# A change to a kernel

A Trainium2 kernel in raw Bass. Each change is traced through the code before it is run; then its result is given, and at the end why.

## The inputs

From the reference program:

~~~python
D_MODEL = 1024
BATCH = 1
SEQ = 256
DEPTH = 2
PLE_DIM = 256
DIFF_HEADS = 8
DIFF_HEAD_DIM = 64
DIFF_V_DIM = 2 * DIFF_HEAD_DIM
MLA_HEADS = 8
MLA_Q_RANK = 384
MLA_KV_RANK = 256
MLA_NOPE_DIM = 64
MLA_ROPE_DIM = 32
MLA_V_DIM = 64
ROPE_THETA = 10000.0
REL_BUCKETS = 32
REL_MAX_DIST = 128
DENSE_FF = 2816
N_EXPERTS = 8
TOP_K = 2
EXPERT_FF = 3584
EXPERT_BLOCK = 128
Q_BLOCK = 128
EPS = 1e-5
DEEPNORM_ALPHA = (2.0 * DEPTH) ** 0.25
DEEPNORM_BETA = (8.0 * DEPTH) ** -0.25
N_DENSE = (DEPTH + 1) // 2
N_MOE = DEPTH // 2
DIFF_Q_COLS = DIFF_HEADS * 2 * DIFF_HEAD_DIM
DIFF_K_COLS = DIFF_HEADS * 2 * DIFF_HEAD_DIM
DIFF_V_COLS = DIFF_HEADS * DIFF_V_DIM
GATE_COLS = 2 * D_MODEL
IN_SIZES = (DIFF_Q_COLS, DIFF_K_COLS, DIFF_V_COLS, MLA_Q_RANK, MLA_KV_RANK, MLA_ROPE_DIM, GATE_COLS)
IN_SPLIT_IDX = [sum(IN_SIZES[:j + 1]) for j in range(len(IN_SIZES) - 1)]
IN_COLS = sum(IN_SIZES)
GRID_W = 64
EPS_2 = 1e-6
A_HEADS = 8
A_KV_HEADS = 2
A_HEAD_DIM = 64
A_BLOCK = 128
def setup_inputs(seed=0):
    out = dict(first_inputs(seed))
    for name, value in second_inputs(seed + 1).items():
        if name != "x":
            out[name + "_2"] = value
    return out
def setup_inputs(seed=0):
    import zlib
    import numpy as np
    out = dict(_drawn_inputs(seed))
    spreads = {}
    factors = {'b_gate': 4.847,
     'diff_subln_g': 3.43,
     'mla_q_norm_g': 4.995,
     'mla_kv_norm_g': 7.088,
     'q_norm_g_2': 8.0,
     'k_norm_g_2': 8.0}
    for name, (base, spread) in spreads.items():
        noise = np.random.default_rng([zlib.crc32(name.encode()), seed]).standard_normal(out[name].shape)
        drawn = base * np.exp(spread * noise) if base else spread * noise
        out[name] = jnp.asarray(drawn.astype(out[name].dtype))
    for name, factor in factors.items():
        out[name] = (out[name] * factor).astype(out[name].dtype)
    return out
~~~

## The kernel

This version passes the check below. Parts that the changes do not touch are left out, as marked.

~~~python
import math
from contextlib import ExitStack
from dataclasses import dataclass
import concourse.bass as bass
from concourse import mybir
from concourse.alu_op_type import AluOpType as ALU
F32 = mybir.dt.float32
F32R = mybir.dt.float32r
I32 = mybir.dt.int32
I16 = mybir.dt.int16
ACT = mybir.ActivationFunctionType
AX = mybir.AxisListType
# ... lines 13 to 20 left out
JOINT = {("wo", 0, 1): "m0", ("wo", 1, 1): "m1", ("wo2", 0, 1): "f20", ("wo2", 1, 1): "f21", ("dn", 0, 1): "n1",
         ("dn", 1, 1): "out"}
# ... lines 23 to 44 left out
    def at(self, *key):
        if self.known is None:
            return None, 0
        return self.known[key]
    def counted(self):
        self.known, self.found, self.n = self.found, {}, {}
class Memory:
# ... lines 52 to 73 left out
    def first(self, t, hl, c):
# ... lines 75 to 77 left out
        with ExitStack() as c0:
# ... lines 79 to 81 left out
            with ExitStack() as c1:
# ... lines 83 to 105 left out
                self.w, self.wT = t("w", [128, 2, 384], F32, c1), t("wT", [128, 2, 384], F32, c1)
# ... lines 107 to 113 left out
        with ExitStack() as c0:
            self.y0 = t("y", [128, 2, 1024], F32, c0)
            with ExitStack() as c1:
                self.hT = hl("hT", [128, 22, 256], c1)
# ... lines 118 to 130 left out
    def moe(self, t, hl, c):
# ... lines 132 to 135 left out
        with ExitStack() as c0:
            self.gate, self.mask = t("gate", [128, 2, 8], F32, c0), t("mask", [128, 2, 8], F32, c0)
            self.pos, self.cnt = t("pos", [128, 2, 8], F32, c0), t("cnt", [1, 8], I32, c0)
            with ExitStack() as c1:
                self.lgt, self.rv = t("lgt", [128, 2, 8], F32, c1), t("rv", [128, 8], F32, c1)
                self.ky, self.oh = t("ky", [128, 2, 8], F32, c1), t("oh", [128, 2, 2, 8], F32, c1)
                self.mm, self.kx = t("mm", [128, 2, 2], F32, c1), t("kx", [128, 2], F32, c1)
                self.g12, self.tri = t("g12", [128, 3, 2], F32, c1), t("tri", [128, 2, 128], F32, c1)
            with ExitStack() as c1:
                self.fg1, self.fb1 = t("fg", [128, 1024], F32, c1), t("fb", [128, 1024], F32, c1)
            self.xs, self.iota = hl("xs", [128, 2, 1024], c0), t("iota", [128, 256], I16, c0)
            self.sel, self.selg = t("sel", [128, 2, 256], F32R, c0), t("selg", [128, 2, 256], F32, c0)
            self.selgT = t("selgT", [128, 2, 256], F32, c0)
            self.hTe, self.hb = hl("hTe", [128, 28, 256], c0), t("hb", [128, 2, 2, 512], F32, c0)
    def second(self, t, hl, c):
        with ExitStack() as c0:
            self.gm, self.odn = t("gm", [128, 4, 2, 512], F32, c0), t("odn", [128, 2, 8, 64], F32, c0)
            with ExitStack() as c1:
                self.bd = t("bd", [128, 2, 32], F32, c1)
                self.qkv = t("qkv", [128, 3, 2, 512], F32, c1)
                self.mk, self.ng = t("mk", [128, 16, 64], F32, c1), t("ng", [128, 64], F32, c1)
                with ExitStack() as c2:
                    self.grid(t, hl, c2)
                with ExitStack() as c2:
                    self.delta(t, c2)
            self.md, self.obT3 = t("md", [128, 2, 1024], F32, c0), hl("obT2", [128, 4, 256], c0)
            self.mT2 = hl("mT2", [128, 8, 256], c0)
        self.hT2 = hl("hT2", [128, 22, 256], c)
        self.cwf, self.sgf = t("cwf", [128, 44, 3], F32, c), t("sgf", [128, 4, 256], F32, c)
        self.ci = [t("ci0", [128, 4, 258], F32, c)]
        with ExitStack() as c0:
            self.gn, self.hrm = t("gn", [128, 1024], F32, c0), t("hrm", [128, 2, 1024], F32, c0)
        self.ci += [t("ci1", [128, 4, 258], F32, c)]
        self.co = [t(f"co{k}", [128, 4, 256], F32, c) for k in range(2)]
    def grid(self, t, hl, c):
        self.ob2 = t("ob2", [128, 2, 512], F32, c)
        self.sqd = t("sqd", [128, 16, 64], F32, c)
        self.sgd = self.sqd[:, :, :].rearrange("p (c k) n -> p c (k n)", c=4)
        with ExitStack() as c1:
            self.qk, self.sqa = t("qka", [128, 2, 10, 64], F32, c1), t("sqa", [128, 4, 320], F32, c1)
            self.gr, self.gg = t("gr", [128, 2, 2, 32], F32, c1), t("gga", [128, 2, 64], F32, c1)
            self.va = t("va", [128, 2, 2, 64], F32, c1)
            self.cw, self.cin = t("cw", [128, 12, 5], F32, c1), [t(f"cin{k}", [128, 4, 260], F32, c1) for k in range(2)]
            self.cv = t("cv", [128, 4, 256], F32, c1)
            self.al, self.sp = t("al", [128, 2, 16], F32, c1), t("sp", [128, 2, 16], F32, c1)
            self.kk2 = t("kk2", [128, 2, 2, 2, 64], F32, c1)
            self.qT2, self.kT2 = t("qT2", [128, 4, 256], F32, c1), t("kT2", [128, 2, 256], F32, c1)
            self.sg_, self.pT2 = t("sg_", [128, 2, 2, 512], F32, c1), t("pT2", [128, 2, 2, 512], F32, c1)
            self.mxg, self.smg = t("mxg", [128, 2, 4], F32, c1), t("smg", [128, 2, 4], F32, c1)
        self.oaT2 = hl("oaT2", [128, 4, 256], c)
    def delta(self, t, c):
# ... lines 187 to 199 stand in the diff
        self.split = None
        if form == "b":
            self.units = [(W, 0, kt, n0 + c, min(256, w - c)) for c in range(0, w, 256)]
        else:
            self.units = [(W, k, min(4, kt - k), n0, w) for k in range(0, kt, 4)]
class Plan:
    def __init__(self, a, m, lead=True):
        self.a, self.m, self.slot, self.gemms, self.order = a, m, {}, {}, []
        for i in range(2):
            self.mixer(i)
            self.ffn(i)
        for l in range(2):
            self.mixer2(l)
            self.ffn2(l)
        self.units, self.unit, self.end = [], {}, []
        held = set(JOINT.values())
        for step in self.order:
            late = step[0] in ("ln", "rms", "out") and step[1] in held
            if step[0] == "u":
                self.unit[step[1:]] = len(self.units)
                self.units.append(self.gemms[step[1]].units[step[2]])
                late = step[1] in JOINT and step[2] == len(self.gemms[step[1]].units) - 1
            self.end.append(len(self.units) + (step[0] == "soon") - late)
        self.split = {g.split for g in self.gemms.values()}
    def gemm(self, key, *args):
        self.gemms[key] = Gemm(*args)
        return [("u", key, j) for j in range(len(self.gemms[key].units))]
    def mixer(self, i):
        a, m = self.a, self.m
        W = a["w_in"][i]
        xt = [("xT", "x0", 4)] if i == 0 else [("xT", "f0", 1)]
        job = []
        for nm, n0 in (("q", 0), ("k", 1024)):
            for cb in range(2):
                job += self.gemm((nm, i, cb), "qkv", m.xT, W, "b", 8, n0 + 512 * cb, 512, xt)
        for cb in range(2):
            job += self.gemm(("v", i, cb), "qkv", m.xT, W, "a", 8, 2048 + 512 * cb, 512, xt)
        o = self.order
        far, bias = lambda *n: [("far", k) for k in n], lambda *n: [("bias", k) for k in n]
        cq = self.gemm(("cq", i), "mla", m.xT, W, "a", 8, 3072, 384, xt)
        ck = self.gemm(("ck", i), "mla", m.xT, W, "a", 8, 3456, 288, xt)
        uq = self.gemm(("uq", i, 0), "mla", m.cqT, a["w_uq"][i], "a", 3, 0, 512, [("cqT", i)])
        uq += self.gemm(("uq", i, 1), "mla", m.cqT, a["w_uq"][i], "a", 3, 512, 256, [("cqT", i)])
        ukv = self.gemm(("ukv", i, 0), "mla", m.ckT, a["w_ukv"][i], "a", 2, 0, 512, [("ckT", i)])
        ukv += self.gemm(("ukv", i, 1), "mla", m.ckT, a["w_ukv"][i], "a", 2, 512, 512, [("ckT", i)])
        if i == 1:
            self.gemms["cq", i].split = "f0"
        if i == 0:
            o += [("embed",)] + job[0:2] + [("tables",)] + job[2:4] + far(0, 1) + cq[0:1] + bias(0) + far(2) + [("angles",)] + cq[1:]
            o += bias(1) + far(3) + ck[0:1] + bias(2) + far(4) + ck[1:] + [("lnorm", i)]
            for k in range(3, 6):
# ... lines 251 to 253 left out
                o += [u] + bias(7 + k) + (far(9 + k) if k < 3 else [])
            o += bias(11) + [("rope", i)] + job[4:6] + [("qTm", i)]
            rest = job[6:]
        else:
            o += cq + ck + [("lnorm", i)] + job[0:2] + [("cT", i)] + job[2:3] + uq + ukv
            o += [("rope", i)] + job[3:5] + [("qTm", i)]
            rest = job[5:]
        o += [("ms", i, 0)]
        for hp in range(4):
            if hp < 3:
                o += [("ms", i, hp + 1)]
            if hp == 3:
                o += [("ds", i, 0)]
            n = len(rest) > 4 - hp
            o += rest[0:1] + [("mt", i, hp)] + rest[1:1 + n] + [("mp", i, hp)]
            del rest[0:1 + n]
        o += rest
        o += [("dstart", i)]
        job = []
        for cb in (2, 3, 0, 1):
            job += self.gemm(("g", i, cb), "gate", m.xT, W, "a", 8, 3744 + 512 * cb, 512, xt)
        for cb in range(2):
            job += self.gemm(("bo", i, cb), "gate", m.obT, a["w_branch_mla"][i], "a", 4, 512 * cb, 512, [("obT", i)])
        o += [("ds", i, 1), ("dw", i, 0)] + job[0:1]
        for h in range(8):
            if h < 7:
                o += [("dw", i, h + 1)]
            o += [("soon",)]
            if h:
                o += [("dp", i, h - 1)]
            o += [("dt", i, h)]
            if h < 6:
                o += [("ds", i, h + 2)]
            if h == 6:
                o += [("gates", i, 1)]
            if h < 7:
                o += job[h + 1:h + 2]
        o += [("dp", i, 7), ("dnorm", i)] + job[8:] + [("gates", i, 0)]
        o += [("oaT", i, 0), ("oaT", i, 4)]
        for cb in range(2):
            o += self.gemm(("bd", i, cb), "merge", m.oaT, a["w_branch_diff"][i], "a", 8, 512 * cb, 512,
                           [("oaT", i, 0), ("oaT", i, 4)])
        o += [("mT", i, 0), ("mT", i, 1)]
        for cb in range(2):
            o += self.gemm(("wo", i, cb), "merge", m.mT, a["w_out"][i], "a", 8, 512 * cb, 512,
                           [("mT", i, 0), ("mT", i, 1)])
        o += [("ln", f"m{i}")]
    def ffn(self, i):
        a, m, o = self.a, self.m, self.order
        xt = [("xT", f"m{i}", 1)]
        if i == 0:
            for cb in range(6):
# ... lines 306 to 312 stand in the diff
        for cb in range(2):
            o += self.gemm(("pg", i, cb), "ple", m.xT, a["w_ple_gate"][i], "a", 8, 512 * cb, 512, xt)
            o += self.gemm(("pp", i, cb), "ple", m.pTe if i == 0 else m.pTe1, a["w_ple_proj"][i], "a", 2, 512 * cb, 512,
                           [("pT", i)])
        if i == 1:
            self.moe(xt)
        o += [("ln", f"f{i}")]
    def moe(self, xt):
        a, m, o = self.a, self.m, self.order
        o += self.gemm(("rt",), "route", m.xT, a["router_w"][0], "a", 8, 0, 8, xt)
        o += [("route",), ("select", 0), ("gather", 0)]
        for ex in range(8):
            W1, W3, W2 = a["expert_w1"][0, ex], a["expert_w3"][0, ex], a["expert_w2"][0, ex]
            xg = [("xg", ex, half, d0) for half in range(2) for d0 in (0, 4)]
            o += [("gains",)] if ex == 7 else []
            o += [("begin", ex), ("turn", ex)]
            for cb in range(7):
                o += self.gemm(("e1", ex, cb), "moe", m.xT, W1, "m", 8, 512 * cb, 512, xg)
                if cb > 0:
                    o += [("across", ex, cb - 1)]
                o += self.gemm(("e3", ex, cb), "moe", m.xT, W3, "m", 8, 512 * cb, 512, xg)
                if cb == 5 and ex < 7:
                    o += [("select", ex + 1)]
            if ex < 7:
                o += [("gather", ex + 1)]
            o += [("across", ex, 6)]
            for cb in range(2):
                o += self.gemm(("e2", ex, cb), "moe", m.hTe, W2, "m", 28, 512 * cb, 512,
                               [("hTe", ex, c) for c in range(7)])
                if cb == 1:
                    o += [("scatter", ex, 0)]
            o += [("scatter", ex, 1), ("finish", ex)]
    def mixer2(self, l):
        a, m, o = self.a, self.m, self.order
        W = a["w_in_2"][l]
        o += [("rms", f"n{l}")]
        xt = [("xT", f"n{l}", 1)]
        din = []
        for j in range(3):
            din.append(self.gemm(("dc", l, j), "conv", m.xT, W, "b", 8, 768 + 512 * j, 512, xt))
        z = self.gemm(("z", l), "conv", m.xT, W, "a", 8, 2336, 512, xt)
        bd = self.gemm(("bd2", l), "conv", m.xT, W, "a", 8, 2304, 32, xt)
        job = []
        for col in range(4):
            job += self.gemm(("gm", l, col), "gate", m.xT, W, "a", 8, 2848 + 512 * col, 512, xt)
        o += [("cstart", l)]
        o += self.gemm(("qa", l), "grid", m.xT, W, "a", 8, 0, 512, xt)
        self.gemms["qa", l].split = f"n{l}"
        o += self.gemm(("ka", l), "grid", m.xT, W, "a", 8, 512, 256, xt)
# ... lines 362 to 377 stand in the diff
        o += [("mdT", l, 0), ("mdT", l, 1)]
        for cb in range(2):
            o += self.gemm(("wo2", l, cb), "merge2", m.mT2, a["w_out_2"][l], "a", 8, 512 * cb, 512,
                           [("mdT", l, 0), ("mdT", l, 1)])
    def delta(self, l, fill):
        o = self.order
        o += [("dd", l)]
        for t in range(2):
            o += [("kq", l, t), ("de", l, t, 0), ("de", l, t, 1), ("gram", l, t)]
        o += fill[0:1]
        for t in range(2):
            o += [("qkT", l, t, 0), ("qkT", l, t, 1)]
        o += fill[1:2]
        for step in range(2):
            K = [(l, step, d) for d in range(2)]
            o += [("t0",) + k for k in K]
            for k in range(1, 6):
                o += [("lq", k) + c for c in K]
                if step == 1 and k < 3:
                    o += [("s1", l, 0, d, k - 1) for d in range(2)]
                o += [("lu", k) + c for c in K]
                if step == 1 and k < 3:
                    o += [("s2", l, 0, d, k - 1) for d in range(2)]
            o += [("du",) + k for k in K]
        for n in range(2):
            o += [("s1", l, 1, d, n) for d in range(2)] + [("s2", l, 1, d, n) for d in range(2)]
        o += [("dend", l)] + fill[2:]
    def ffn2(self, l):
        a, m, o = self.a, self.m, self.order
        o += [("rms", f"f2{l}"), ("fstart", l)]
        xt = [("xT", f"f2{l}", 1)]
        for cb in range(6):
# ... lines 410 to 418 stand in the diff
    def __init__(self, k, e):
        self.e, self.p, self.m, self.a, self.c = e, k.plan, k.m, k.a, k.counts
        self.at = k.counts.at
        self.prev, self.next_unit, self.tiles = None, 0, 2
    def up(self, name, *keys):
        sem, by = self.c.up(name, *keys)
        self.prev = (sem, self.c.n[name])
        return sem, by
    def psum(self, *key):
        return self.m.ps[self.p.slot[key]]
    def run(self):
        order, j = self.p.order, 0
        while j < len(order):
            if order[j][0] == "begin":
                n = j
                while order[n][0] != "finish":
                    n += 1
                self.expert(order[j][1], j + 1, n)
                j = n
            else:
                self.step(j)
            j += 1
    def step(self, j):
        self.j = j
        self.ahead(min(self.p.end[j] + AHEAD, len(self.p.units)))
        self.do(self.p.order[j])
    def more(self):
        self.ahead(min(self.p.end[self.j] + 1 + AHEAD, len(self.p.units)))
    def ahead(self, n):
        while self.next_unit < n:
            self.weights(self.next_unit)
            self.next_unit += 1
    def weights(self, u):
        pass
    def expert(self, ex, j0, j1):
        state = self.state()
        n = dict(self.c.n)
        with self.e.If(self.count[ex] > 128):
            self.tiles = 2
            for j in range(j0, j1):
                self.step(j)
        self.restore(state)
        self.c.n = n
        with self.e.Else():
            self.tiles = 1
            for j in range(j0, j1):
                self.step(j)
    def state(self):
        return self.prev, self.next_unit
    def restore(self, state):
        self.prev, self.next_unit = state
class Tensor(Engine):
# ... lines 471 to 488 left out
    def do(self, step):
# ... lines 490 to 511 left out
        elif what == "qTm":
            self.e.wait_ge(*self.at("rope", a[0]))
            q4 = self.m.qr[:, :, :].rearrange("p t (h n) -> p t h n", h=8)
            for nm, src in (("q", q4), ("k", self.m.kk)):
                for h0 in (0, 4):
                    self.heads("mla", src, ("hT" + nm, a[0], h0), h0, 4, 96)
# ... lines 518 to 554 left out
        elif what == "ctr":
            self.conv_turn(*a)
        elif what == "gT":
            self.e.wait_ge(*self.at("grope", a[0], 1))
            self.grid_turn(a[0])
        elif what == "gs":
            self.grid_scores(*a)
        elif what == "gt":
            self.turn_scores("grid", self.m.sg_, ("gt",) + a, ("gexp",) + a, a[1] % 2, 4)
        elif what == "gp":
            self.grid_values(*a)
        elif what == "obT2":
            self.e.wait_ge(*self.at("ob2", a[0], 3))
            self.turned("grid", self.m.ob2, ("obT2",) + a, 0, 4)
        elif what in ("dd", "de", "kq", "gram", "qkT", "t0", "lq", "lu", "du", "s1", "s2"):
            self.delta(what, *a)
# ... lines 571 to 580 left out
    def joint(self, g):
# ... lines 582 to 585 left out
        for t in range(2):
            c = slice(t * 128, t * 128 + 128)
            for j in (n - 2, n - 1):
                u = self.p.unit[g, j]
                _, k0, kc, n0, w = self.p.units[u]
                if t == 0:
                    for need in G.needs[j:j + 1] if len(G.needs) == n else G.needs:
                        self.e.wait_ge(*self.at(*need))
# ... lines 594 to 602 left out
    def unit(self, g, j):
# ... lines 604 to 618 left out
        elif j == 0:
            for need in G.needs:
                self.e.wait_ge(*self.at(*need))
# ... lines 622 to 755 left out
    def diff_values(self, i, h):
# ... lines 757 to 761 left out
        e.wait_ge(*self.at("dwT", i, h))
        e.matmul(ps[:, 640:768], m.wT[:, b, 0:128], v(0), start=True, stop=False)
        e.matmul(ps[:, 640:768], m.wT[:, b, 128:256], v(1), start=False, stop=True)
        ins = e.matmul(ps[:, 512:640], m.wT[:, b, 256:384], v(0), start=True, stop=True)
# ... lines 766 to 820 left out
    def conv_turn(self, l, j):
        e, m = self.e, self.m
        key = ("ctr", l, j)
# ... lines 824 to 845 left out
    def grid_scores(self, l, hp):
# ... lines 847 to 849 left out
        ps = self.fill(("gs", l, hp), ("gs", l, hp))
# ... lines 851 to 855 left out
        ins.then_inc(*self.up("mm_grid", ("full", "gs", l, hp)))
    def grid_values(self, l, hp):
        e, m, b = self.e, self.m, hp % 2
        ps = self.fill(("gp", l, hp), ("ob2", l, hp))
        e.wait_ge(*self.at("gt", l, hp))
# ... lines 861 to 867 left out
        ins.then_inc(*self.up("mm_grid", ("full", "gp", l, hp)))
    def delta(self, what, *a):
        if what in ("dd", "de", "kq", "gram", "qkT"):
            self.delta_front(what, *a)
        elif what == "s1" or what == "s2":
            self.delta_scan(what, *a)
        else:
            self.delta_inverse(what, *a)
    def delta_front(self, what, l, t=0, d=0):
        e, m = self.e, self.m
        key = (what, l, t, d) if what in ("de", "qkT") else (what, l, t) if what != "dd" else (what, l)
# ... lines 879 to 932 left out
    def delta_inverse(self, what, *a):
# ... lines 934 to 954 left out
        else:
# ... lines 956 to 960 left out
            ps = self.fill(key, ("qdT",) + K)
# ... lines 962 to 973 left out
    def delta_scan(self, what, l, step, d, n):
# ... lines 975 to 977 left out
        S = m.S[d][(2 * step + n) % 2]
        before = (l, step, d, 0) if n else (l, 0, d, 1)
        half = lambda h: slice(64 * (h % 2), 64 * (h % 2) + 64)
        if what == "s1":
            if first:
                return
            if n == 0:
                e.wait_ge(*self.at("qdT", *K))
            e.wait_ge(*self.at("S", *before))
            self.on_state(("s1",) + K4, ("vn",) + K4, m.dwT[d], S, r)
            return
        if n == 0:
            e.wait_ge(*self.at("kd", *K))
        e.wait_ge(*(self.at("u", *K) if first else self.at("vn", *K4)))
        ps = self.fill(("s2",) + K4, ("od",) + K4)
        for h in range(8):
            ins = e.matmul(ps[half(h), h // 2 * 64:h // 2 * 64 + 64], m.kd[d][r, h * 64:h * 64 + 64],
                           m.u[d][r, h * 64:h * 64 + 64], start=True, stop=True)
        ins.then_inc(*self.up("mm_delta", ("full", "s2") + K4))
        for h in range(8):
            ins = e.matmul(ps[r, 512 + h * 64:512 + h * 64 + 64], m.qkT[t][d][r, h * 64:h * 64 + 64],
                           m.u[d][r, h * 64:h * 64 + 64], start=True, stop=True)
        ins.then_inc(*self.up("mm_delta", ("full", "o") + K4))
        if not first:
            self.on_state(("sq",) + K4, ("oq",) + K4, m.qdT[d], S, r)
# ... lines 1003 to 1012 left out
class Scalar(Engine):
# ... lines 1014 to 1024 left out
    def root(self, key):
        n = {"cq": (0, 2), "ck": (2, 4), "ln": (0, 1), "rms": (12, 13), "dn": (0, 16), "gn8": (0, 8), "gn2": (0, 2),
# ... lines 1027 to 1031 left out
    def do(self, step):
# ... lines 1033 to 1056 left out
        elif what == "qTm":
            for nm, dst in (("q", m.qTm), ("k", m.kTm)):
                for h0 in (0, 4):
                    self.heads("mla", ("hT" + nm, a[0], h0), dst, h0, 4, 96)
# ... lines 1061 to 1073 left out
        elif what == "dt":
            e.wait_ge(*self.at("full", "dt", *a))
            e.activation(m.wT[:, a[1] % 2, :], self.psum("dv", *a)[:, 0:384], ACT.Copy) \
                .then_inc(*self.up("a_diff", ("dwT",) + a))
# ... lines 1078 to 1083 left out
        elif what == "gates":
            c = slice(2 * a[1], 2 * a[1] + 2)
            e.wait_ge(*self.at("ev", "g", a[0], 2 * a[1] + 1))
            e.activation(m.g[:, c], m.g[:, c], ACT.Sigmoid).then_inc(*self.up("a_gate", ("gate",) + a))
        elif what == "dnorm":
            self.root(("dn", a[0]))
# ... lines 1090 to 1122 left out
        elif what == "silu":
            e.wait_ge(*self.at("tap", *a))
            e.activation(m.sgd, m.cv[:, :, :], ACT.Sigmoid).then_inc(*self.up("a_conv", ("tsg",) + a))
        elif what == "ctr":
            e.wait_ge(*self.at("full", "ctr", *a))
            e.activation(m.qkv[:, a[1]], bands(self.psum("ctr", *a)), ACT.Copy).then_inc(*self.up("a_conv", ("ctr",) + a))
        elif what == "gn":
            self.root((("gn8", "gn2")[a[2]],) + a[0:2])
        elif what == "gT":
# ... lines 1132 to 1135 left out
        elif what == "gs":
            self.soft("grid", m.sg_, m.mxg, m.smg, a[1] % 2, ((0, 0, 256), (1, 256, 256)), ("gmx",) + a, ("gexp",) + a)
        elif what == "gt":
            e.wait_ge(*self.at("full", "gt", *a))
            e.activation(m.pT2[:, a[1] % 2, :, :], bands(self.psum("gt", *a)), ACT.Copy) \
                .then_inc(*self.up("a_grid", ("gt",) + a))
        elif what == "obT2":
            self.high("grid", ("obT2",) + a, bands(self.psum("obT2", *a), 4), m.oaT2[0][:, :, :])
        elif what == "qknorm":
            self.root(("qk0", a[0]))
            self.root(("qk1", a[0]))
        elif what in ("dd", "de", "kq", "qkT", "t0", "lq", "du"):
            self.delta(what, *a)
# ... lines 1149 to 1154 left out
        elif what == "fend":
            self.convolved(a[0], 5, 1)
    def product(self, g, G):
        e, m, nm = self.e, self.m, g[0]
        if nm in ("bo", "bd", "wo", "w2", "w3", "pp", "e3", "oat", "od", "wo2", "dn"):
            if nm == "w3":
                cb, n = g[1], G.w // 128
                e.wait_ge(*self.at("ev", "w3", cb))
                e.activation(m.hT[0][:, 4 * cb:4 * cb + n, :],
                             m.tmp[:, 0:2 * G.w].rearrange("p (k n) -> p k n", n=256), ACT.Copy) \
                    .then_inc(*self.up("hi_ffn", ("hiT", "hT", cb)))
# ... lines 1166 to 1211 left out
        elif nm == "dc":
            if g[2] == 2:
                e.wait_ge(*self.at("tap", g[1], 0))
            e.activation(m.cin[g[2] % 2][:, :, 2:258], bands(ps, 4), ACT.Copy).then_inc(*self.up("a_conv", ("ev",) + g))
        elif nm == "z":
            e.activation(m.zs[:, :, :], bands(ps), ACT.Sigmoid).then_inc(*self.up("a_conv", ("zsg", g[1])))
# ... lines 1218 to 1237 left out
    def convolved(self, l, cb, k):
# ... lines 1239 to 1243 left out
        else:
            e.wait_ge(*self.at("fm", l, cb))
            e.activation(m.hT2[0][:, 4 * cb:4 * cb + n, :], m.co[1][:, 0:n, :], ACT.Copy) \
                .then_inc(*self.up("hi_ffn2", ("hiT", "hT2", l, cb)))
# ... lines 1248 to 1284 left out
    def rms(self, tag):
        l = int(tag[-1])
        g = ("dn", l - 1) if tag[0] == "n" else ("wo2", l)
# ... lines 1288 to 1309 left out
    def delta(self, what, *a):
        e, m = self.e, self.m
        d = a[-1]
        if what == "dd":
            ps = self.psum("dd", *a)
            e.wait_ge(*self.at("sm0", *a))
            e.activation(m.dsm[:, 1], m.dsm[:, 0], ACT.Exp)
            e.activation(m.dsm[:, 2], m.dsm[:, 2], ACT.Exp)
            for a_ in range(2):
                hp = slice(64 * a_, 64 * a_ + 64)
                for c in range(2):
                    src = ps[hp, 512 * c + 64:512 * c + 96].rearrange("p (t r a) -> p t r a", t=2, a=2)[:, :, :, a_]
                    ins = e.activation(m.gt[hp, c], src, ACT.Exp)
            ins.then_inc(*self.up("a_delta", ("sme",) + a))
        elif what == "de":
            e.wait_ge(*self.at("e1", *a))
            e.activation(m.E[d], m.E[d], ACT.Exp, scale=-1.0).then_inc(*self.up("a_delta", ("e2",) + a))
        elif what == "kq":
            self.copy(("kq",) + a, ("kq",) + a, m.W[a[1]][:, :, :], 0, 1024, 2)
        elif what == "qkT":
            self.copy(("qkT",) + a, ("qkT",) + a, m.qkT[a[1]][d][:, :], 0, 512)
        elif what == "t0":
            self.copy(("t0",) + a, ("TT",) + a, m.W[d][:, 1, :], 0, 512)
        elif what == "lq":
            self.copy(("lq",) + a, ("q",) + a, m.Q[d][:, :], 0, 512)
        elif what == "du":
            self.copy(("du",) + a, ("u",) + a, m.u[d][:, :], 0, 512)
            e.wait_ge(*self.at("full", "dT", *a))
            for nm, dst, o in (("wT", m.dwT[d], 0), ("qdT", m.qdT[d], 256)):
                src = bands(self.psum("dT", *a))[:, :, o:o + 256].rearrange("p c (r n) -> p c r n", r=4)
                e.activation(dst[:, :, :].rearrange("p r (c n) -> p c r n", c=2), src, ACT.Copy) \
                    .then_inc(*self.up("a_delta", (nm,) + a))
# ... lines 1342 to 1346 left out
class Vector(Engine):
# ... lines 1348 to 1367 left out
    def do(self, step):
# ... lines 1369 to 1428 left out
                     (ALL, ALL, ALL))
        elif what == "route":
            self.route()
        elif what == "select":
            self.select(a[0])
        elif what == "gather":
            for d0 in (0, 4):
                key = ("xg", a[0], 1, d0)
                e.wait_ge(*self.at("full", *key))
                e.tensor_copy(m.xT[1][:, d0:d0 + 4, :], bands(self.psum(*key), 4)).then_inc(*self.up("d_moe", key))
        elif what == "across":
            ex, cb = a
            n = 128 * self.tiles
            self.low("moe", ("hTe", ex, cb), bands(self.psum("ac", ex, cb), 4)[:, :, 0:n], m.hTe,
                     (ALL, slice(4 * cb, 4 * cb + 4), slice(0, n)))
        elif what == "scatter":
            yy = m.y1[:, :, 512 * a[1]:512 * a[1] + 512]
            e.wait_ge(*self.prev)
            e.wait_ge(*self.at("full", "sc", *a))
            e.tensor_tensor(yy, yy, bands(self.psum("sc", *a)), ALU.add).then_inc(*self.up("d_moe", ("y",) + a))
        elif what == "rms":
            self.rms(a[0])
        elif what == "out":
            for t in range(2):
                self.add_tile(("dn", 1, 1), t)
        elif what == "cstart":
            for k in range(2):
                e.memset(m.cin[k][:, :, 0:2], 0.0)
                ins = e.memset(m.cin[k][:, :, 258:260], 0.0)
            ins.then_inc(*self.up("d_conv", ("edges", a[0])))
        elif what == "tap":
            self.tap(*a)
        elif what == "silu":
            e.wait_ge(*self.at("tsg", *a))
            e.tensor_tensor(m.cv[:, :, :], m.cv[:, :, :], m.sgd, ALU.mult).then_inc(*self.up("d_conv", ("cv",) + a))
        elif what == "gn":
            self.grid_norm(*a)
        elif what == "gr":
            self.grid_rope(*a)
        elif what == "gs":
            b = a[1] % 2
            e.wait_ge(*self.at("full", "gs", *a))
            e.tensor_scalar(m.sg_[:, b], bands(self.psum("gs", *a)), 0.125, None, ALU.mult) \
                .then_inc(*self.up("d_grid", ("gs",) + a))
            self.maxima("grid", m.sg_, m.mxg, b, ((0, 0, 256), (1, 256, 256)), ("gmx",) + a)
        elif what == "gt":
            b = a[1] % 2
            e.wait_ge(*self.at("gexp", *a))
            e.reciprocal(m.smg[:, b, :], m.smg[:, b, :]).then_inc(*self.up("d_grid"))
        elif what == "gp":
            self.heads_out("grid", ("gp",) + a, m.smg, m.ob2, ("ob2",) + a)
# ... lines 1480 to 1486 stand in the diff
        elif what in ("dd", "de", "gram", "t0", "lu", "du"):
            self.delta(what, *a)
        elif what in ("s1", "s2"):
            self.delta_scan(what, *a)
        elif what == "dend":
            self.delta_end(a[0])
        elif what == "odT":
            self.low("merge2", ("odT",) + a, bands(self.psum("odT", *a), 4), m.obT3, (ALL, ALL, ALL))
        elif what == "mdT":
            self.low("merge2", ("mdT",) + a, bands(self.psum("mdT", *a), 4), m.mT2,
                     (ALL, slice(4 * a[1], 4 * a[1] + 4), ALL))
        elif what == "fstart":
            for k in range(2):
                e.memset(m.ci[k][:, :, 0:1], 0.0)
                ins = e.memset(m.ci[k][:, :, 257:258], 0.0)
            ins.then_inc(*self.up("d_ffn2"))
        elif what == "fend":
            self.convolve(a[0], 5, 1)
    def tables(self):
        e, m = self.e, self.m
        e.wait_ge(*self.at("ld", "pq"))
        e.wait_ge(*self.at("ld", "pk"))
        e.tensor_scalar(m.part[:, 0, :], m.pk[:, :], 12, None, ALU.arith_shift_right)
        e.tensor_scalar(m.part[:, 1, :], m.pk[:, :], 4095, None, ALU.bitwise_and)
        e.tensor_scalar(m.pqp[:, 0, :], m.pq[:, :], 12, None, ALU.arith_shift_right)
        e.tensor_scalar(m.pqp[:, 1, :], m.pq[:, :], 4095, None, ALU.bitwise_and).then_inc(*self.up("d_table"))
        e.wait_ge(*self.prev)
        e.tensor_copy(m.fk[:, :, :], m.part[:, :, :])
        e.tensor_copy(m.fq[:, :, :], m.pqp[:, :, :]).then_inc(*self.up("d_table"))
        e.wait_ge(*self.prev)
        n, lo = m.ge[0][:, 0:384], m.ge[1][:, 0:384]
        for k, o, q0, w in ((0, 0, 0, 256), (1, 256, 128, 128)):
            e.tensor_scalar(n[:, o:o + w], m.fk[:, 0, q0:q0 + w], m.fq[:, 0, k:k + 1], 4096.0, ALU.subtract, ALU.mult)
            ins = e.tensor_scalar(lo[:, o:o + w], m.fk[:, 1, q0:q0 + w], m.fq[:, 1, k:k + 1], None, ALU.subtract)
        ins.then_inc(*self.up("d_table"))
        e.wait_ge(*self.prev)
        e.tensor_tensor(n, n, lo, ALU.add).then_inc(*self.up("d_table"))
        e.wait_ge(*self.prev)
        e.tensor_scalar(m.nT[:, :], n, -1.0, 255.0, ALU.max, ALU.min).then_inc(*self.up("d_table", ("nT",)))
        e.wait_ge(*self.at("ld", "own"))
        e.wait_ge(*self.at("ld", "cmask"))
        e.wait_ge(*self.at("full", "step"))
        e.tensor_tensor(m.dt[:, :, :], self.psum("step")[:, 0:8].unsqueeze(1).broadcast_to([128, 4, 8]),
                        m.own[:, 0:4].unsqueeze(2).broadcast_to([128, 4, 8]), ALU.mult) \
            .then_inc(*self.up("d_table", ("dt",)))
    def put_bias(self, i):
        e, m, ps = self.e, self.m, self.psum("far", i)
        e.wait_ge(*self.at("full", "bias", i))
        if i < 8:
            k = slice(16 * i, 16 * i + 16)
            dst = m.bias[:, :, :].rearrange("p h (a n) -> p h a n", a=3)[:, :, 0:3:2, k]
# ... lines 1538 to 1579 left out
    def latent_norm(self, i):
        e, m = self.e, self.m
        e.wait_ge(*self.at("ev", "ck", i))
        for nm, dst, n, g, gn, o in (("cq", m.cq, 384, m.gq, "gq", 0), ("ck", m.ck, 256, m.gk, "gk", 2)):
# ... lines 1584 to 1589 left out
            e.wait_ge(*self.at("ld", gn, i))
# ... lines 1591 to 1670 left out
    def diff_norm(self, i):
# ... lines 1672 to 1679 left out
        self.rsqrt(("dn", i), r, r, 1.0 / 128, 1e-5, post=1.0 - (0.8 - 0.6 * math.exp(-0.3 * i)))
# ... lines 1681 to 1686 left out
    def layernorm(self, tag):
        e, m, x, i = self.e, self.m, self.m.x, int(tag[1])
        y = {"m": m.x, "f0": m.y0, "f1": m.y1}[tag if tag[0] == "f" else "m"]
        g, b, gn, bn = {"m": (m.lg, m.lb, "lg", "lb"), "f0": (m.fg, m.fb, "fg", "fb"),
# ... lines 1691 to 1694 left out
        for t in range(2):
# ... lines 1696 to 1704 left out
            if t == 0:
                e.wait_ge(*self.at("ld", gn, i))
# ... lines 1707 to 1732 left out
    def product(self, g, G):
# ... lines 1734 to 1753 left out
        elif nm == "bo":
            e.wait_ge(*self.at("gate", g[1], 1))
# ... lines 1756 to 1758 left out
        elif nm in ("bd", "od"):
            dst, gate = (m.m, m.g) if nm == "bd" else (m.md, m.gm)
            if nm == "bd":
                e.wait_ge(*self.at("gate", g[1], 0))
            e.wait_ge(*self.at("full", *g))
            e.tensor_tensor(dst[:, :, cols], bands(ps), gate[:, g[2]], ALU.mult).then_inc(*self.up("d_merge", ("ev",) + g))
            e.wait_ge(*self.prev)
            e.tensor_tensor(dst[:, :, cols], dst[:, :, cols], gate[:, 2 + g[2]], ALU.add) \
                .then_inc(*self.up("d_merge", ("m" if nm == "bd" else "md",) + g[1:]))
        elif nm in ("wo", "w2"):
# ... lines 1769 to 1772 left out
        elif nm in ("wo2", "dn"):
# ... lines 1774 to 1779 left out
        elif nm == "w3":
            cb, n = g[1], 2 * G.w
            e.wait_ge(*self.at("ev", "w1", cb))
            if cb:
                e.wait_ge(*self.at("hiT", "hT", cb - 1))
            e.wait_ge(*self.at("full", *g))
            e.tensor_tensor(m.tmp[:, 0:n], ps[:, 0:n], m.sgm[:, 0:n], ALU.mult).then_inc(*self.up("d_ffn", ("ev",) + g))
            self.low("ffn", ("hT", cb), m.tmp[:, 0:n].rearrange("p (k n) -> p k n", n=256), m.hT,
# ... lines 1788 to 1804 left out
        elif nm == "z":
            e.wait_ge(*self.at("zsg", g[1]))
            e.tensor_tensor(m.zs[:, :, :], bands(ps), m.zs[:, :, :], ALU.mult).then_inc(*self.up("d_conv", ("ev",) + g))
        elif nm == "oat":
# ... lines 1809 to 1812 left out
    def route(self):
# ... lines 1814 to 1848 left out
        e.tensor_tensor(m.gate[:, :, :], m.oh[:, 0, :, :], m.oh[:, 1, :, :], ALU.add)
# ... lines 1850 to 1859 left out
    def select(self, ex):
# ... lines 1861 to 1867 left out
        for t in range(2):
            e.tensor_scalar(m.selg[:, t, :], m.iota[:, :], m.pos[:, t, ex:ex + 1], m.gate[:, t, ex:ex + 1], ALU.is_equal,
# ... lines 1870 to 1873 left out
    def rms(self, tag):
        e, m = self.e, self.m
        l = int(tag[-1])
        g = ("dn", l - 1, 1) if tag[0] == "n" else ("wo2", l, 1)
        for t in range(2):
# ... lines 1879 to 1889 left out
            if t == 0:
                e.wait_ge(*self.at("ld", "gn", tag))
            e.scalar_tensor_tensor(m.hrm[:, t, :], m.x[:, t, :], r, m.gn[:, :], ALU.mult, ALU.mult) \
# ... lines 1893 to 1908 left out
    def tap(self, l, j, k):
        e, m, cin = self.e, self.m, self.m.cin[j % 2]
        if k == 0:
            if j == 0:
                e.wait_ge(*self.at("ld", "cw", l))
                e.wait_ge(*self.at("edges", l))
            else:
                e.wait_ge(*self.at("full", "ctr", l, j - 1))
            e.wait_ge(*self.at("ev", "dc", l, j))
        else:
            e.wait_ge(*self.at("tapped", l, j, k - 1))
        for c in range(4):
            wc = m.cw[:, 4 * j + c, k:k + 1]
            if k == 0:
                ins = e.tensor_scalar(m.cv[:, c, :], cin[:, c, 0:256], wc, None, ALU.mult)
            else:
                ins = e.scalar_tensor_tensor(m.cv[:, c, :], cin[:, c, k:k + 256], wc, m.cv[:, c, :], ALU.mult, ALU.add)
        ins.then_inc(*self.up("d_conv", ("tapped", l, j, k), ("tap", l, j)))
# ... lines 1927 to 1936 left out
    def grid_rope(self, l, t):
# ... lines 1938 to 1941 left out
        tb = lambda k: m.gr[:, t, k, :].rearrange("p (a n) -> p a n", a=2).unsqueeze(1).broadcast_to([128, 10, 2, 16])
        cs, sn = tb(0), tb(1)
        r = [m.sqa[:, k, :].rearrange("p (h a n) -> p h a n", h=10, a=2) for k in range(4)]
        if t == 0:
            e.wait_ge(*self.at("ld", "gr", l))
# ... lines 1947 to 1974 left out
    def delta(self, what, *a):
# ... lines 1976 to 1994 left out
            e.tensor_tensor(m.dsm[:, 3], m.dsm[:, 1], m.bd[:, :, 0:16], ALU.mult).then_inc(*self.up("d_delta", ("sm3", l)))
# ... lines 1996 to 2003 left out
            e.tensor_scalar(m.E[d], m.E[d], 0.0, None, ALU.max).then_inc(*self.up("d_delta", ("e1",) + a))
        elif what == "gram":
# ... lines 2006 to 2008 left out
            for d in range(2):
                e.wait_ge(*self.at("e2", *a, d))
                e.tensor_tensor(halves(m.A[t][d]), product(0), halves(m.E[d]), ALU.mult).then_inc(*self.up("d_delta", ("A0",) + a + (d,)))
                if t == 1:
                    e.wait_ge(*self.at("full", "qkT", l, 0, d))
# ... lines 2014 to 2031 left out
            e.tensor_tensor(w, w, ps[:, o:1024], ALU.subtract).then_inc(*self.up("d_delta", ("W",) + a))
        else:
# ... lines 2034 to 2037 left out
            e.tensor_tensor(m.R[d][:, :, 64:128], kh, wide(sm(3, t, d)), ALU.mult).then_inc(*self.up("d_delta", ("R",) + K))
            e.wait_ge(*self.at("full", "lu", 5, *K))
            e.tensor_tensor(heads(m.Q[d][:, :]), qh, wide(sm(1, t, d)), ALU.mult).then_inc(*self.up("d_delta", ("qf",) + K))
            e.tensor_tensor(heads(m.kd[d][:, :]), kh, wide(sm(2, t, d)), ALU.mult).then_inc(*self.up("d_delta", ("kd",) + K))
    def delta_scan(self, what, l, step, d, n):
# ... lines 2043 to 2047 left out
        if what == "s1":
# ... lines 2049 to 2056 left out
            e.tensor_tensor(new[:, :, :], old[:, :, :], m.gt[:, c, t, 4 * d:4 * d + 4].unsqueeze(2).broadcast_to([128, 4, 64]), ALU.mult) \
# ... lines 2058 to 2063 left out
            e.tensor_copy(new[:, :, :], sv).then_inc(*self.up("d_delta", ("S",) + K4))
        else:
            e.wait_ge(*self.at("sg", *K4))
            e.tensor_tensor(new[:, :, :], new[:, :, :], sv, ALU.add).then_inc(*self.up("d_delta", ("S",) + K4))
# ... lines 2068 to 2070 left out
            e.tensor_copy(oo, ps[r, 512:1024]).then_inc(*self.up("d_delta", ("od",) + K4))
        else:
            e.tensor_tensor(oo, oo, ps[r, 512:1024], ALU.add).then_inc(*self.up("d_delta", ("od",) + K4))
# ... lines 2074 to 2077 left out
    def delta_end(self, l):
# ... lines 2079 to 2086 left out
        e.tensor_tensor(of, of, m.zs[:, :, :], ALU.mult).then_inc(*self.up("d_delta", ("odn", l)))
    def convolve(self, l, cb, k):
# ... lines 2089 to 2094 left out
        if cb:
            e.wait_ge(*self.at("hiT", "hT2", l, cb - 1))
        for tap in range(3):
            e.wait_ge(*self.prev)
            for c in range(n):
                wc = m.cwf[:, 22 * k + 4 * cb + c, tap:tap + 1]
                if tap == 0:
                    ins = e.tensor_scalar(co[:, c, :], ci[:, c, 0:256], wc, None, ALU.mult)
                else:
                    ins = e.scalar_tensor_tensor(co[:, c, :], ci[:, c, tap:tap + 256], wc, co[:, c, :], ALU.mult, ALU.add)
# ... lines 2105 to 2108 left out
        else:
# ... lines 2110 to 2112 left out
            self.low("ffn2", ("hT2", l, cb), co[:, 0:n, :], m.hT2, (ALL, slice(4 * cb, 4 * cb + n), ALL))
class Pool(Engine):
# ... lines 2115 to 2139 left out
    def do(self, step):
# ... lines 2141 to 2159 left out
        elif what == "pT":
            i = a[0]
            if i == 0:
                e.wait_ge(*self.at("ev", "w2", 1))
# ... lines 2164 to 2182 left out
        elif what == "rms" and a[0] == "n0":
            e.wait_ge(*self.at("y", 7, 1))
            self.rows(("gn", "n0"), m.gn[:, :], w["norm_mix_g_2"][0:1, :], 1024)
        elif what == "mdT" and a[1] == 1:
            l = a[0]
            e.wait_ge(*self.at("md", *a))
            self.rows(("gn", f"f2{l}"), m.gn[:, :], w["norm_ffn_g_2"][l:l + 1, :], 1024)
        elif what == "fend" and a[0] == 0:
            e.wait_ge(*self.at("hT2", 0, 5))
            self.rows(("gn", "n1"), m.gn[:, :], w["norm_mix_g_2"][1:2, :], 1024)
        elif what == "cstart":
# ... lines 2194 to 2196 left out
            self.load(("gr", l), m.gr[:, :, :, :], w["c_grid"])
# ... lines 2198 to 2239 left out
class Sync(Engine):
# ... lines 2241 to 2243 left out
    def run(self):
# ... lines 2245 to 2252 left out
        e.wait_ge(*self.at("ev", "dn", 1, 0))
        for t in range(2):
            e.wait_ge(*self.at("ev", "dn", 1, 1, t))
# ... lines 2256 to 2294 left out
def constants():
# ... lines 2296 to 2308 left out
    for low in (True, False):
        for k in range(6):
            b = 1 << k
            blk = (i // (2 * b)) == (j // (2 * b))
            up, dn = (i, j) if low else (j, i)
            ms.append(blk & (up % (2 * b) >= b) & (dn % (2 * b) < b))
    dn = np.tile(np.stack(ms, 1).astype(f), (2, 1, 1))
# ... lines 2316 to 2321 left out
    return {"c_step": step, "c_own": own, "c_ident": np.eye(128, dtype=f), "c_invf": invf[None], "c_cmask": cm,
            "c_rev": np.arange(8, 0, -1).astype(f)[None], "c_grid": np.ascontiguousarray(grid),
            "c_tri": np.ascontiguousarray(tri), "c_iota": np.arange(256, dtype=np.int16)[None],
            "c_dn": np.ascontiguousarray(dn)}
# ... lines 2326 to 2346 left out
~~~

## The check

Each version is built for the chip and then run in the instruction-level simulator with its race detector on. The run must end, and the outputs must be finite and agree with the reference within bounds. A version can fail by a data race, a semaphore race, a deadlock, NaN or inf, wrong values, a read of memory that it has not written, or a refusal by the build. The simulator fills memory that was never written with NaN and refuses most reads of bytes that still belong to an earlier tile. The race detector takes semaphore waits and drains, with what follows from them, as order. Queue order serves between TensorE's matmuls and transposes, except in the row-tile case below; on another engine it does not order a compute instruction's write after an earlier compute instruction's read, whatever the distance. It also counts as data races, when nothing orders them, two engines on one PSUM bank and 32-partition quadrant, reads included; two matmuls from different row tiles of one tiling mode into one bank and quadrant; and two Pool instructions in which different Q7 cores both read or both write the same 16 partitions, the cores being counted from each operand's start partition. A wait on an engine's compute instruction covers its earlier compute instructions. Most reads of SBUF or PSUM bytes last written under another tensor's name are refused, padding included.

## Change 1, to the kernel above

~~~diff
--- before.py
+++ after.py
@@ -187,13 +187,13 @@
         two = lambda name, shape: [t(f"{name}{d}", shape, F32, c) for d in range(2)]
         self.dsm, self.gt = t("sm4", [128, 4, 2, 16], F32, c), t("gt", [128, 2, 2, 8], F32, c)
         self.S = [[t(f"S{d}{k}", [128, 4, 64], F32, c) for k in range(2)] for d in range(2)]
+        self.u, self.dwT, self.qdT = two("u", [128, 512]), two("wT", [128, 4, 128]), two("qdT", [128, 4, 128])
         self.R, self.W, self.Q = two("R", [128, 8, 128]), two("W", [128, 2, 512]), two("Q", [128, 512])
         self.E = [r[:, 0:4, :].rearrange("p a b -> p (a b)") for r in self.R]
         self.A = [[self.gm[:, 1, d, :] for d in range(2)], two("A", [128, 512])]
+        self.qkT = [[t(f"qkT{tt}{d}", [128, 512], F32, c) for d in range(2)] for tt in range(2)]
+        self.kd = two("kd", [128, 512])
         self.zs = t("zs", [128, 2, 512], F32, c)
-        self.qkT = [[t(f"qkT{tt}{d}", [128, 512], F32, c) for d in range(2)] for tt in range(2)]
-        self.u, self.dwT = two("u", [128, 512]), two("wT", [128, 4, 128])
-        self.qdT, self.kd = two("qdT", [128, 4, 128]), two("kd", [128, 512])
 class Gemm:
     def __init__(self, stage, x, W, form, kt, n0, w, needs=()):
         self.stage, self.x, self.form, self.kt, self.n0, self.w, self.needs = stage, x, form, kt, n0, w, needs
@@ -306,7 +306,8 @@
                 for nm, W in (("w1", a["dense_w1"][0]), ("w3", a["dense_w3"][0])):
                     o += self.gemm((nm, cb), "ffn", m.xT, W, "b", 8, 512 * cb, min(512, 2816 - 512 * cb), xt)
             for cb in range(2):
-                o += self.gemm(("w2", cb), "ffn", m.hT, a["dense_w2"][0], "a", 22, 512 * cb, 512, [("hT", 5)])
+                o += self.gemm(("w2", cb), "ffn", m.hT, a["dense_w2"][0], "a", 22, 512 * cb, 512,
+                               [("hT", c) for c in range(6)])
         else:
             o += [("yx",)]
         o += [("pT", i)]
@@ -362,16 +363,16 @@
         tap = lambda j, *k: [("tap", l, j, k_) for k_ in k]
         gs, gt, gp = ([(nm, l, hp) for hp in range(4)] for nm in ("gs", "gt", "gp"))
         u = din[0] + din[1] + job[0:4] + din[2] + bd + job[4:6]
+        oat = [self.gemm(("oat", l, cb), "gate", m.oaT2, a["w_o_attn_2"][l], "a", 4, 512 * cb, 512, [("obT2", l)])
+               for cb in range(2)]
         o += [u[0], ("gn", l, 0, 0), u[1], ("gn", l, 0, 1), ("gr", l, 0)]
-        o += [u[2], ("gn", l, 1, 0), u[3], ("gn", l, 1, 1), ("gr", l, 1), ("gT", l)]
-        o += [u[4], gs[0], u[5]] + tap(0, 0, 1) + [u[6], gs[1]] + tap(0, 2, 3) + [u[7], gt[0]] + tap(0, 4)
-        o += [u[8], ("silu", l, 0), gp[0], gs[2], gt[1], u[9], ("ctr", l, 0)] + tap(1, 0, 1) + [gp[1], u[10]] + tap(1, 2, 3)
-        o += [gs[3], gt[2], u[11]] + tap(1, 4) + [("silu", l, 1), gp[2], gt[3], u[12], ("ctr", l, 1)] + tap(2, 0, 1)
-        o += [gp[3], u[13]] + tap(2, 2, 3, 4) + [("obT2", l), ("silu", l, 2)]
-        for cb in range(2):
-            o += self.gemm(("oat", l, cb), "gate", m.oaT2, a["w_o_attn_2"][l], "a", 4, 512 * cb, 512, [("obT2", l)])
-            o += [("ctr", l, 2), ("qknorm", l)] if cb == 0 else []
-        self.delta(l, z + job[6:])
+        o += [u[2], ("gn", l, 1, 0), u[3], ("gn", l, 1, 1), ("gr", l, 1)]
+        o += [u[4], ("gT", l), u[5], gs[0], gs[1]] + tap(0, 0, 1) + [u[6], gt[0]] + tap(0, 2, 3)
+        o += [u[7], gp[0], gs[2]] + tap(0, 4) + [("silu", l, 0), u[8], gt[1], ("ctr", l, 0)] + tap(1, 0, 1)
+        o += [u[9], gp[1], gs[3]] + tap(1, 2, 3) + [u[10], u[11], gt[2]] + tap(1, 4) + [("silu", l, 1)]
+        o += [u[12], gp[2], gt[3], ("ctr", l, 1), ("qknorm", l)] + tap(2, 0, 1)
+        o += [u[13], gp[3]] + tap(2, 2, 3, 4) + [z[0], ("obT2", l), ("silu", l, 2), z[1], ("ctr", l, 2)]
+        self.delta(l, oat[0] + oat[1] + job[6:])
         o += [("odT", l)]
         for cb in range(2):
             o += self.gemm(("od", l, cb), "merge2", m.obT3, a["w_o_dn_2"][l], "a", 4, 512 * cb, 512, [("odT", l)])
@@ -410,9 +411,9 @@
             for k in range(2):
                 o += self.gemm(("up", l, cb, k), "ffn2", m.xT, a["w_up_2"][l], "b", 8, 2816 * k + 512 * cb,
                                min(512, 2816 - 512 * cb), xt)
-        o += [("fend", l)]
-        for cb in range(2):
-            o += self.gemm(("dn", l, cb), "ffn2", m.hT2, a["w_down_2"][l], "a", 22, 512 * cb, 512, [("hT2", l, 5)])
+        need = [("hT2", l, c) for c in range(6)]
+        dn = [self.gemm(("dn", l, cb), "ffn2", m.hT2, a["w_down_2"][l], "a", 22, 512 * cb, 512, need) for cb in range(2)]
+        o += dn[0][0:1] + [("fend", l)] + dn[0][1:] + dn[1]
         if l == 1:
             o += [("out", "out")]
 class Engine:
@@ -1480,7 +1481,7 @@
         elif what == "obT2":
             self.low("grid", ("obT2",) + a, bands(self.psum("obT2", *a), 4), m.oaT2, (ALL, ALL, ALL))
         elif what == "qknorm":
-            e.wait_ge(*self.at("ctr", a[0], 2))
+            e.wait_ge(*self.at("ctr", a[0], 1))
             for j, post in ((0, 0.125), (1, 1.0)):
                 self.head_norm("d_grid", (f"qk{j}", a[0]), m.qkv[:, j].rearrange("p t (h n) -> p (t h) n", n=64), 16, None,
                                m.sqd[:, :, :], 16 * j, 1.0, post, ("qkn", a[0]))
~~~

### Trace

**1. The hunks.**
- `delta` layout: `u`, `dwT` and `qdT` move ahead of `R`; `qkT` and `kd` come after `A`; `zs` goes last. Names and shapes stay.
- `ffn`, `w2`: the need `("hT", 5)` becomes `("hT", c)` for six values of c.
- `mixer2`: `gT`, `gs`, `gt`, `gp`, `tap`, `silu` and `ctr` are interleaved anew. `qknorm` moves before `tap(2)`, `z` moves before `delta`, and `oat` becomes delta's fill.
- `ffn2`: `dn` gets six needs, and its first unit precedes `fend`.
- Vector `qknorm` waits for `("ctr", l, 1)` instead of 2.

**2. Byte offsets of the overlay.** `grid` and `delta` start at the same base (each inside `c2`).
- Grid, rows padded to 32 bytes: `ob2` 0–4096, `sqd` –8192, then `qka` –13312, `sqa` –18432, `gr` –18944, `gga` –19456, `va` –20480, `cw` –20736, `cin` –29056, `cv` –33152, `al`/`sp` –33408, `kk2` –35456, `qT2` –39552, `kT2` –41600, `sg_` –49792, `pT2` –57984.
- `oaT2` reuses the start of `c1`: as two fp32-sized halves it takes 8192–16384.
- New delta: `sm4`, `gt`, `S` –4736, `u` –8832, `wT` –12928, `qdT` –17024, `R` –25216, `W` –33408, `Q` –37504, `A` –41600, `qkT` –49792, `kd` –53888, `zs` –57984.

The old sum also ends at 57984, so space does not grow.

**3. Is `oaT2` overwritten before `oat` reads it?** `oat` has kt 4 in form "a", so one unit per cb. The fill list is `oat0, oat1, job[6], job[7]`. Then `fill[0:1]` is oat0 after both `gram` steps, and `fill[1:2]` is oat1 after the `qkT` steps. Up to there delta writes `sm4`, `gt`, `E` (in `R`, from 17024), `W`, `Q`, `A` and `qkT`, none of them inside 8192–16384. The tensors inside are `u`, `dwT` and `qdT`, written on Scalar in `du`, the last two after `e.wait_ge(*self.at("full", "dT", *a))`. Tensor issues that after oat1, and the Trainium skill's TensorE page says matmuls start and complete in program order. Under the old layout `R` and `W` would have hit `oaT2`; the reordered lines avoid it.

**4. Is `zs` written while grid data is live?** `zs` at 53888–57984 is exactly `pT2[:, 1]`. Its last reader is `gp` 3 on Tensor, listed before `z[0]` and `z[1]`. The first write, Scalar's `e.activation(m.zs...)`, takes the product of z's PSUM, complete only at `z[1]`, so `gp` 3 has finished. Scalar's own earlier write by `gt` 3 was consumed by `gp` 3, which waits on `("gt", l, hp)`. Vector multiplies after `zsg`. Even unpadded, `zs` would reach only 16 bytes of `mxg`, last needed at `gs` 3.

**5. The other delta writes over grid bytes.** `E` covers `gr`, `va`, `cw` and part of `cin`. Vector reads `cw` and `cin` in the taps, and queue order does not protect a later Vector write. Tensor's `ctr` 2 transposes the `cv` of `silu` 2, which follows the last tap; Tensor's `de` is issued later, and Vector's `de` works on its result. The exact `ctr` wait is left out. `W` covers `cv`, read by `ctr`; `Q` and `A` cover `kk2`, consumed by `gT`, and `qT2` and `kT2`, consumed by the `gs` steps; `qkT` covers `sg_`, consumed by the `gt` steps; `kd` covers `pT2[:, 0]`, consumed by `gp` 2. All precede delta on Tensor.

**6. `qknorm` on an earlier wait.** It norms `qkv[:, 0]` and `qkv[:, 1]`, filled by `ctr` 0 and 1; waiting for 1 covers Scalar's earlier 0. Scratch `sqd` is also `sgd`.
- Vector's read of `sgd` in `silu` 1 comes before cv(1), then Tensor `ctr` 1, then Scalar `ctr` 1, then this wait.
- Scalar's next `sgd` write waits on `("tap", l, 2)`; those Vector taps are listed after `qknorm`, and a wait on an engine's compute instruction covers its earlier compute instructions.

Does `du`, which needs the v band, lose its only order after `ctr` 2? Vector's `gram` has `e.wait_ge(*self.at("e2", *a, d))`, a Scalar instruction behind `ctr` 2, and `du` comes later. That removed order is replaced.

**7. The attention interleave, buffers by `hp % 2`.** The order is gs0, gs1, gt0, gp0, gs2, gt1, gp1, gs3, gt2, gp2, gt3, gp3.
- gs2 writes `sg_[0]` after `full gs 2`, behind gt0 on Tensor; gs3 is likewise behind gt1.
- gt2 writes `pT2[0]` behind gp0; gt3 is behind gp1.
- `smg[0]`: Vector's gp0 precedes its gs2, whose `gmx` Scalar needs. gp1 precedes gs3.

For the reciprocal before gp2: tap(1,4) waits only for a tap older than gt2, but `silu` 1 waits for `tsg`, which depends on that tap, issued after the reciprocal. So it is ordered.

**8. Convolution.** dc2 is u[8] and u[9], evacuated into `cin[0]` after `("tap", l, 0)`; tap(0,4) comes before u[8]. tap(1,0) follows ctr 0 and tap(2,0) follows ctr 1, each waiting for `full ctr` of j−1. No step waits on a later tap.

**9. `oat` inside delta.** Gate columns 0 and 1 come from job[0:4], u[4] to u[7], long finished. `od` later adds `gate[:, 2 + g[2]]`, while `A[0]` occupies `gm[:, 1]`, which suggests that oat's products land in bands 2 and 3. The oat product lines are left out.

Vector's `gram` at t=1 waits for `full qkT, l, 0, d`, which Tensor issues after oat0. A cycle would need oat0's or qkT's PSUM slot to await an evacuation by that same `gram`, or qkT to take oat0's slot. z[0] stood at that place before; `fill` is left out, so this stays open without a printed fault.

**10. `w2` and `dn`.** kt 22 gives units at k = 0, 4, …, 20: six, matching six needs. Unit j reads bands 4j to 4j+3, which `low` for cb = j fills; the last has two bands. `joint` prints `G.needs[j:j+1] if len(G.needs) == n`; the matching branch of `unit` is left out, but its visible alternative waits for all needs at j = 0, which is slower and still safe. If dn[0][0] waits for `("hT2", l, 5)`, Vector and Scalar do not stop there: the product is due only at the last unit, so they go on to `fend`. With per-unit needs, `fend` writes bands 20–21 while Tensor reads 0–3.

**11. Later overlays.** `mT2` and `gn` now lie over `u`, `dwT`, `qdT` and `R`. `gn` is loaded after `("md", l, 1)`, which depends on the `od` matmuls behind every scan matmul. `mT2` is written from the `mdT` transposes, later still.

**12. Weighing.** No certain fault appears. The riskiest new access is delta's fill reading `oaT2` inside delta's memory; the `full dT` wait before the `dwT` and `qdT` writes closes it for these two, with `zs` on `pT2[:, 1]` second. The remaining doubt is the unseen PSUM slot table for oat0, where a deadlock would be the first candidate. The forecast is a pass.

Verdict before the run: it passes the check (chance of passing: 82 in 100).

### Result

The version passed the check. It also gave the right result on a Trainium2 chip.

## Why change 1 passed

A near version failed with a data race:

~~~text
RaceCondition: Single-core race (core 0)
READ(oaT2h_149) without proper synchronization with prior op WRITE(R1_158) which is DVE instruction #1386, but this READ is only synchronized with DVE instructions through #1383.
Prior Instruction I-10078 : DVE TensorTensor wait:S[mm_delta]>=8 out=[dt.float32@R1_158_set:[[1024, 128], [1, 512]]] in=[dt.float32@ps0_set:[[1024, 128], [1, 512]], dt.float32@sm4_151_set+24:[[128, 128], [1, 8], [0, 64]]] op=AluOpType.subtract  update:S[d_delta]++1
[cut]
~~~

From that version to this one:

~~~diff
--- before.py
+++ after.py
@@ -188,10 +188,10 @@
         self.dsm, self.gt = t("sm4", [128, 4, 2, 16], F32, c), t("gt", [128, 2, 2, 8], F32, c)
         self.S = [[t(f"S{d}{k}", [128, 4, 64], F32, c) for k in range(2)] for d in range(2)]
+        self.u, self.dwT, self.qdT = two("u", [128, 512]), two("wT", [128, 4, 128]), two("qdT", [128, 4, 128])
         self.R, self.W, self.Q = two("R", [128, 8, 128]), two("W", [128, 2, 512]), two("Q", [128, 512])
         self.E = [r[:, 0:4, :].rearrange("p a b -> p (a b)") for r in self.R]
         self.A = [[self.gm[:, 1, d, :] for d in range(2)], two("A", [128, 512])]
         self.qkT = [[t(f"qkT{tt}{d}", [128, 512], F32, c) for d in range(2)] for tt in range(2)]
-        self.u, self.dwT = two("u", [128, 512]), two("wT", [128, 4, 128])
-        self.qdT, self.kd = two("qdT", [128, 4, 128]), two("kd", [128, 512])
+        self.kd = two("kd", [128, 512])
         self.zs = t("zs", [128, 2, 512], F32, c)
 class Gemm:
~~~

The riskiest point is that `oat[0]` and `oat[1]` now run as fills inside `delta`, so `oaT2` must survive delta's early writes into the memory it shares with `grid`. Counted from the shared base with the printed shapes, `oaT2` occupies 8192–16384.

The near version lists `R` directly after `S`. That puts R0 at 4736–8832, R1 at 8832–12928 and `W` at 12928–21120. `E[1]` is the first half of R1, so delta's `de` step writes inside `oaT2`'s high half before oat0 reads it. This fits the message: `READ(oaT2h_149)` against `WRITE(R1_158)`, a DVE subtract of 512 columns. The reading instruction is cut; an oat matmul is likely.

The moved line `self.u, self.dwT, self.qdT = ...` fills 4736–17024, so `R` starts at 17024. The tensors now over `oaT2` are first written in `du`. For `dwT` and `qdT`, `e.wait_ge(*self.at("full", "dT", *a))` waits on Tensor work issued after oat1; the TensorE page states that matmuls complete in program order. The wait inside `copy` for `u` is left out.

The rule that the message reports is the check's: an access needs waits or drains that order it after another engine's earlier write of the same bytes. A wait alone would not have been enough, because the check also refuses most reads of bytes last written under another tensor's name, this one among them; the repair moves the memory instead. The earlier passing kernel also had `R` after `S`, but it ran `oat` before `self.delta`.

The trace in hindsight. The forecast was right. Step 3 decided it, with step 2's offsets: it named the overlay of `oaT2` and said that in the old order `R` and `W` would have hit it, which the near run confirms for R1.

Step 5 is false in "`E` covers `gr`, `va`, `cw` and part of `cin`". `E[0]` is 17024–19072 and `E[1]` 21120–23168, so they meet the end of `sqa`, `gr`, part of `gga` and part of `cin`. `va` (19456–20480) and `cw` (20480–20736) lie under R0's second half.

Step 9's PSUM slots and step 10's branch of `unit` rested on left-out lines. The pass settles both for the check: no deadlock and no race there.

To carry over. When work is moved into a phase whose memory overlays its operand, add up the byte ranges of what that phase writes before the moved reads, and find the wait that holds back each first write over the operand.
